# A change to a kernel

A Trainium2 kernel in raw Bass. Each change is traced through the code before it is run; then its result is given, and at the end why.

## The inputs

From the reference program:

~~~python
D_MODEL = 1024
BATCH = 1
SEQ = 128
DEPTH = 2
DEC_BATCH = 1
DEC_SEQ = 256
PAST_LEN = 128
GRID_W = 64
N_MIXERS = 2
N_RWKV_LAYERS = (DEPTH + 1) // 2
N_NA_LAYERS = DEPTH // 2
HEAD_DIM = 64
N_HEADS = D_MODEL // HEAD_DIM
DECAY_LORA = 64
ICLR_LORA = 64
GATE_LORA = 128
WIN_ROWS = 8
WIN_COLS = 16
N_GROUPS = 4
EXPERTS_PER_GROUP = 4
N_EXPERTS = N_GROUPS * EXPERTS_PER_GROUP
TOP_K_IN_GROUP = 2
D_EXPERT = 256
N_MOD = 6
NORM_EPS = 1e-6
GN_EPS = 64e-5
ATTN_BLOCK = 128
kernel_name = 'bidir_rwkv7_natten_hmoe_step'
~~~

The reference program's inputs, by name, type and shape:

~~~text
x_prompt: float32 [1, 128, 1024]
x_sample: float32 [1, 256, 1024]
c: float32 [1, 1024]
state_rwkv: float32 [1, 1, 2, 16, 64, 64]
cache_na_k: float32 [1, 1, 128, 16, 64]
cache_na_v: float32 [1, 1, 128, 16, 64]
c_ctx: float32 [1024]
norm_mix: float32 [2, 1024]
norm_ffn: float32 [2, 1024]
ada_w: float32 [2, 1024, 6144]
ada_b: float32 [2, 6144]
rwkv_mu: float32 [1, 6, 1024]
rwkv_w_r: float32 [1, 1024, 1024]
rwkv_w_k: float32 [1, 1024, 1024]
rwkv_w_v: float32 [1, 1024, 1024]
rwkv_w_o: float32 [1, 1024, 1024]
rwkv_w0: float32 [1, 2, 1024]
rwkv_w1: float32 [1, 2, 1024, 64]
rwkv_w2: float32 [1, 2, 64, 1024]
rwkv_a0: float32 [1, 2, 1024]
rwkv_a1: float32 [1, 2, 1024, 64]
rwkv_a2: float32 [1, 2, 64, 1024]
rwkv_g1: float32 [1, 1024, 128]
rwkv_g2: float32 [1, 128, 1024]
rwkv_k_k: float32 [1, 1024]
rwkv_k_a: float32 [1, 1024]
rwkv_r_k: float32 [1, 16, 64]
rwkv_lnx_g: float32 [1, 1024]
rwkv_lnx_b: float32 [1, 1024]
na_w_qkv: float32 [1, 1024, 3072]
na_w_o: float32 [1, 1024, 1024]
na_rpb: float32 [1, 16, 15, 31]
moe_w_grp: float32 [2, 1024, 4]
moe_b_grp: float32 [2, 4]
moe_w_exp: float32 [2, 1024, 16]
moe_b_exp: float32 [2, 16]
moe_w1: float32 [2, 16, 1024, 256]
moe_w3: float32 [2, 16, 1024, 256]
moe_w2: float32 [2, 16, 256, 1024]
final_norm: float32 [1024]
~~~

## The kernel

This version passes the check below. Parts that the changes do not touch are left out, as marked.

~~~python
from contextlib import ExitStack
import numpy as np
import concourse.bass as bass
from concourse import mybir
F32 = mybir.dt.float32
BF16 = mybir.dt.bfloat16
I32 = mybir.dt.int32
ALU = mybir.AluOpType
ACT = mybir.ActivationFunctionType
AX = mybir.AxisListType
P = 128
D = 1024
DC = D // P
CTX, LAT = 128, 256
T = CTX + LAT
NT = T // P
H, HD = 16, 64
NS = 6
PIECE = 2048
NE, DE = 16, 256
OVER = 2 * T // (P + 1)
BLOCKS = NE + OVER
# ... lines 23 to 26 left out
GRID, ROWS = 64, LAT // 64
# ... lines 28 to 33 left out
S_Y, S_PF, S_PB, S_AF, S_AB, S_R, S_K, S_V, S_NKK = range(9)
NSLAB = 9
def constants():
# ... lines 37 to 66 left out
    col = np.arange(GRID)
# ... lines 68 to 82 left out
        self.slab = sb("slab", [P, NSLAB, SLAB])
        self.ring = sb("ring", [P, NS, PIECE])
        self.ws = sb("ws", [P, 9984])
        self.ident = sb("ident", [P, P])
# ... lines 87 to 102 left out
        self.psum = ctx.enter_context(nc.psum_tensor("psum", [P, 8, 512], F32))
# ... lines 104 to 128 left out
    def whole(src, parts=DC):
# ... lines 130 to 170 left out
def load_piece(k, eng, n, first=0):
    if n >= len(k.plan) or k.plan[n] is None:
        return
    slot, before = n % NS, n - NS
# ... lines 175 to 179 left out
    for dst, src in k.plan[n](slot):
# ... lines 181 to 192 left out
def phase_inputs(k):
# ... lines 194 to 197 left out
    rows = [k.ws[0:n, 128 * i:128 * i + 128] for i, n in enumerate((128, 48, 96))]
# ... lines 199 to 266 left out
def phase_ada(k, layer):
    nc = k.nc
    first = k.taken
    k.taken += 24
    multiplied, copied, turned, added = (k.sem(f"ada{layer}_{n}") for n in ("multiplied", "copied", "turned", "added"))
    rows = k.ws[0:2, 0:48 * P]
    acc = k.psum[:, NS, 0:96]
    @k.block()
    def _(block):
# ... lines 276 to 308 left out
        def _(dve):
            dve.wait_ge(turned, 1)
            bias = k.vec[:, V_ADAB + 48 * layer:V_ADAB + 48 * layer + 48]
            nc.vector.tensor_tensor(k.mod[:], acc.rearrange("p (j s) -> p j s", s=2),
                                    bias.unsqueeze(2).to_broadcast([P, 48, 2]), ALU.add).then_inc(added, 1)
def phase_norm(k, name, x_slab, h_slab, tmp_slab, v_gain, mod_at):
# ... lines 315 to 323 left out
    def _(block):
        @block.scalar
        def _(act):
# ... lines 327 to 330 left out
            if mod_at is not None:
                for c in range(4, DC):
                    act.wait_ge(scaled, c - 3)
                    for s, (t0, t1) in enumerate(((0, CTX), (CTX, T))):
                        nc.scalar.activation(h[:, c, t0:t1], tmp[:, c, t0:t1], ACT.Identity,
                                             bias=k.mod[:, mod_at + c, s:s + 1], scale=gs[:, c, s:s + 1]).then_inc(out_act, 1)
# ... lines 337 to 365 left out
def phase_rwkv_project(k):
    nc = k.nc
    first = k.taken
# ... lines 369 to 374 left out
    r3, k3, v3 = k.act3(S_R), k.act3(S_K), k.tok3(S_V)
# ... lines 376 to 460 left out
def phase_rwkv_rates(k):
    nc = k.nc
    first = k.taken
# ... lines 464 to 472 left out
    norm2, norm, inverse = (k.ws[0:H, 2200 + T * i:2200 + T * i + T] for i in range(3))
    mid = [k.ws[:, 3356 + 24 * d:3356 + 24 * d + 24] for d in range(2)]
    state = k.ws[0:HD, 3410:3410 + 2 * D]
    k3, kk, sq = k.act3(S_K), k.act3(S_NKK), k.act3(S_AF)
# ... lines 477 to 480 left out
    def _(block):
        @block.tensor
        def _(pe):
            w = take_piece(k, pe, first)
            def outer(i, src):
                for d in range(2):
                    rows = slice(HD * d, HD * d + HD)
                    for c in range(DC):
                        o = 16 * i + 8 * d + c
                        if c >= 3:
                            pe.wait_ge(z_read, o - 2)
                        elif i:
                            pe.wait_ge(z_read, 8 * (2 * i + d - 1))
                        nc.tensor.matmul(z_bank(d, c), w[rows, D * i + c * P:D * i + c * P + P], src[rows, :],
                                         start=True, stop=True).then_inc(z_done, 1)
# ... lines 496 to 523 left out
        def _(act):
# ... lines 525 to 536 left out
            for d in range(2):
                dst = k.act3((S_AF, S_AB)[d])
                for c in range(DC):
                    act.wait_ge(z_done, 16 + 8 * d + c + 1)
                    nc.scalar.activation(dst[:, c, :], z_bank(d, c), ACT.Sigmoid,
                                         bias=k.vec[:, V_A0 + 8 * d + c:V_A0 + 8 * d + c + 1]).then_inc(z_read, 1)
# ... lines 543 to 581 left out
def phase_scan(k):
# ... lines 583 to 587 left out
    exp_ok, staged, rate_ok, ar_ok, tmp_ok, kb_ok = (pair(n) for n in ("exp_ok", "staged", "rate_ok", "ar_ok", "tmp_ok", "kb_ok"))
    a_done, a_ok, t_done, t_ok, x_done, x_ok, xt_done, xt_ok = (
        pair(n) for n in ("a_done", "a_ok", "t_done", "t_ok", "x_done", "x_ok", "xt_done", "xt_ok"))
    x_init, r_done, r_ok, u_done, u_ok, y_done, y_ok = (
        pair(n) for n in ("x_init", "r_done", "r_ok", "u_done", "u_ok", "y_done", "y_ok"))
    khat_ok, kt_done, kt_ok, s_done, s_copied, s_out, s_step, s_ok = (
# ... lines 594 to 599 left out
        n, after = TILE[step][d], TILE[min(step + 1, 2)][d]
# ... lines 601 to 636 left out
    def _(block):
        @block.tensor
        def _(pe):
            for step in range(3):
                with pe.Fori(0, 2) as half:
                    for odd in range(2):
                        q = 2 * half + odd
                        for d, b in enumerate(D2):
# ... lines 645 to 647 left out
                            for g in range(2):
                                for e in range(2):
                                    rows = slice(64 * e, 64 * e + 64)
# ... lines 651 to 686 left out
                        for d, b in enumerate(D2):
                            pe.wait_ge(staged[d], at(step, q, 2, 2))
                            pe.wait_ge(xt_ok[d], at(step, q, NL, NL))
                            for u in range(4):
                                e, c = u // 2, u % 2
                                rows = slice(64 * e, 64 * e + 64)
# ... lines 693 to 726 left out
                        for d, b in enumerate(D2):
                            if step < 2:
                                pe.wait_ge((s_copied, s_step)[step][d], (step + 1) * q + (step + 1))
                            for u in range(4):
                                e, c = u // 2, u % 2
                                rows = slice(64 * e, 64 * e + 64)
# ... lines 733 to 739 left out
        def _(act):
            def exps(d, q, n, odd):
# ... lines 742 to 744 left out
                ins = (exc, inc, inc) if d == 0 else (inc, exc, exc)
                for dst, src, sign in zip((ar[:, :, 0, :], ar[:, :, 1, :], kb[:, 0, :, :]), ins, (-1, -1, 1)):
                    nc.scalar.activation(dst, src, ACT.Exp, scale=DECAY * (sign if d == 0 else -sign)).then_inc(exp_ok[d], 1)
            for d in range(2):
                exps(d, 0, TILE[0][d], 0)
            for step in range(3):
                with act.Fori(0, 2) as half:
                    for odd in range(2):
# ... lines 753 to 756 left out
                        for l in range(NL):
                            for d, b in enumerate(D2):
                                act.wait_ge(xt_done[d], at(step, q, NL, l + 1))
                                if l == 0:
                                    nc.scalar.copy(b.xt, k.psum[:, b.bank + 2, :].rearrange("p (u t) -> p u t", u=4)).then_inc(xt_ok[d], 1)
# ... lines 762 to 764 left out
                        for d, b in enumerate(D2):
                            act.wait_ge(r_done[d], at(step, q, 1, 1))
                            nc.scalar.copy(b.r.rearrange("p (e c) n -> p e (c n)", e=2), k.psum[:, b.bank:b.bank + 2, 0:P]).then_inc(r_ok[d], 1)
                        if step < 2:
                            for d, b in enumerate(D2):
                                act.wait_ge(kt_done[d], at(step, q, 1, 1))
                                nc.scalar.copy(b.kt.rearrange("p g c f -> p (g c f)"), k.psum[:, b.bank + 3, :]).then_inc(kt_ok[d], 1)
                        for d, b in enumerate(D2):
                            act.wait_ge(u_done[d], at(step, q, 1, 1))
                            nc.scalar.copy(b.u.rearrange("p u n -> p (u n)"), k.psum[:, b.bank + 2, 0:256]).then_inc(u_ok[d], 1)
                        if step == 0:
                            for d, b in enumerate(D2):
                                act.wait_ge(s_done[d], at(step, q, 1, 1))
                                nc.scalar.copy(b.s_ctx[:, bass.ds(2 * q, 2), :].rearrange("p c n -> p (c n)"), k.psum[:, b.bank + 1, 0:P]).then_inc(s_copied[d], 1)
        @block.vector
        def _(dve):
            def scaled(d, q, n, odd, ahead, part):
# ... lines 782 to 785 left out
                if part == 0:
                    dve.wait_ge(exp_ok[d], 3 * ahead + 3)
                    nc.vector.tensor_tensor(ar[:, :, 0, :], ar[:, :, 0, :], nkk, ALU.mult).then_inc(ar_ok[d], 1)
                    nc.vector.tensor_tensor(ar[:, :, 1, :], ar[:, :, 1, :], r, ALU.mult).then_inc(ar_ok[d], 1)
                elif part == 1:
                    for c in range(2):
                        nc.vector.tensor_scalar(b.tmp[:, c, :], b.a[:, bass.ds(2 * q + c, 1), toks].squeeze(1),
                                                k.vec[:, bass.ds(2 * q + (V_KA + c), 1)], k.omka[:, bass.ds(2 * q + c, 1)],
                                                ALU.mult, ALU.add).then_inc(tmp_ok[d], 1)
                    dve.wait_ge(tmp_ok[d], 3 * ahead + 2)
                    nc.vector.tensor_tensor(b.tmp, b.tmp, key, ALU.mult).then_inc(tmp_ok[d], 1)
                else:
                    dve.wait_ge(rate_ok[d], ahead + 1)
                    nc.vector.scalar_tensor_tensor(kb[:, 1, :, :], b.rate, -1.0, kb[:, 0, :, :], ALU.mult, ALU.mult).then_inc(kb_ok[d], 1)
                    dve.wait_ge(tmp_ok[d], 3 * ahead + 3)
                    dve.wait_ge(kb_ok[d], 2 * ahead + 1)
# ... lines 802 to 808 left out
            for step in range(3):
                with dve.Fori(0, 2) as half:
                    for odd in range(2):
                        q = 2 * half + odd
                        for d, b in enumerate(D2):
                            for g, dst in enumerate((b.ak, b.ab)):
                                dve.wait_ge(a_done[d], at(step, q, 2, g + 1))
                                src = k.psum[:, b.bank + 2 * g:b.bank + 2 * g + 2, :].rearrange("p e (c g t) -> p (e c) g t", c=2, g=2)
                                dst = dst.rearrange("p e c g t -> p (e c) g t")
                                for part, cols in ((slice(0, P), b.late), (b.early, b.early)):
                                    mask = k.causal[part, d, :, cols].unsqueeze(1).to_broadcast([part.stop - part.start, 4, 2, 64])
                                    nc.vector.tensor_tensor(dst[part, :, :, cols], src[part, :, :, cols], mask, ALU.mult).then_inc(a_ok[d], 1)
                        for l in range(NL):
# ... lines 822 to 830 left out
                            for d, b in enumerate(D2):
# ... lines 832 to 840 left out
                                nc.vector.tensor_tensor(early, early, src, ALU.add).then_inc(x_ok[d], 1)
# ... lines 842 to 844 left out
                        if step == 1:
                            for d, b in enumerate(D2):
# ... lines 847 to 849 left out
                                dve.wait_ge(s_done[d], at(1, q, 1, 1))
                                nc.vector.tensor_tensor(b.s, b.s0, w_end, ALU.mult).then_inc(s_step[d], 1)
                                dve.wait_ge(s_step[d], 2 * q + 1)
                                nc.vector.tensor_tensor(b.s, b.s, k.psum[:, b.bank + 1, 0:P].rearrange("p (c n) -> p c n", c=2),
                                                        ALU.add).then_inc(s_step[d], 1)
                                dve.wait_ge(s_step[d], 2 * q + 2)
                                nc.vector.tensor_tensor(k.s0t[:, d, bass.ds(2 * q, 2), :], b.s, w_mid, ALU.mult).then_inc(s_ok[d], 1)
                        for d, b in enumerate(D2):
# ... lines 858 to 861 left out
                            for e in range(2):
                                rows = slice(64 * e, 64 * e + 64)
# ... lines 864 to 867 left out
                                else:
                                    nc.vector.tensor_tensor(y, y, src, ALU.add).then_inc(y_ok[d], 1)
        @block.gpsimd
        def _(pool):
# ... lines 872 to 878 left out
            for step in range(3):
                with pool.Fori(0, 2) as half:
                    for odd in range(2):
# ... lines 882 to 886 left out
                        for d, b in enumerate(D2):
                            n = TILE[step][d]
                            nc.gpsimd.tensor_copy(b.v.rearrange("p c e n -> p (c e n)"),
                                                  k.tok3(S_V)[:, n, bass.ds(256 * q, 256)]).then_inc(staged[d], 1)
                            if step == 2:
                                pool.wait_ge(s_ok[d], 4)
                            nc.gpsimd.tensor_copy(b.s0, k.s0t[:, d, bass.ds(2 * q, 2), :]).then_inc(staged[d], 1)
                        if step < 2:
                            for d, b in enumerate(D2):
# ... lines 896 to 898 left out
                                for g in range(2):
                                    nc.gpsimd.tensor_tensor(b.kbs[odd][:, g, :, :], b.kbs[odd][:, g, :, :], w_end, ALU.mult).then_inc(khat_ok[d], 1)
# ... lines 901 to 904 left out
        def _(sp):
            new = k.a["new_state"][0, 0]
            with sp.Fori(0, 4) as q:
                for d, b in enumerate(D2):
                    sp.wait_ge(s_copied[d], q + 1)
                    dst = new[d][bass.ds(4 * q, 4)]
                    for e in range(2):
                        sp.dma_start(dst.rearrange("(c e) i j -> e i c j", e=2)[e],
                                     b.s_ctx[64 * e:64 * e + 64, bass.ds(2 * q, 2), :]).then_inc(s_out[d], 16)
            for d in range(2):
                sp.wait_ge(s_out[d], 128)
def residual(k, dve, x, c, acc, gate_at, sem):
    for s, (t0, t1) in enumerate(((0, CTX), (CTX, T))):
        k.nc.vector.scalar_tensor_tensor(x[:, c, t0:t1], acc[:, t0:t1], k.mod[:, gate_at + c, s:s + 1], x[:, c, t0:t1],
                                         ALU.mult, ALU.add).then_inc(sem, 1)
def phase_rwkv_out(k):
    nc = k.nc
    first = k.taken
# ... lines 923 to 926 left out
    (block_in, cast_in, x_in, rates_sum, bonus_a, bonus_b, bonus_t, mean_done, less_mean, y_squared, var_done, var_eps, var_root,
     rstd_ok, bonus_done, bonus_read, vt_done, bonus_ok, rs_done, y_scaled, y_affine, y_bonus, g_done, y_gated, x_turned, x_read,
     o_done, o_read, omka2_ok) = (k.sem("post_" + n) for n in names)
# ... lines 930 to 934 left out
    af, ab, r3, k3, v3, xt, x = (k.act3(S_AF), k.act3(S_AB), k.act3(S_R), k.act3(S_K), k.tok3(S_V), k.tok3(S_NKK), k.act3(S_AB))
    @k.block()
    def _(block):
        @block.tensor
        def _(pe):
# ... lines 940 to 981 left out
            for o in range(DC):
# ... lines 983 to 992 left out
                last.then_inc(o_done, 1)
                k.used[first + 1 + o // 2] = (o_done, o + 1)
        @block.sync
        def _(sp):
# ... lines 997 to 999 left out
            sp.dma_start(k.ws[0:H, 1160:1160 + D], k.a["c_headcast"]).then_inc(cast_in, 16)
            prefetch(k, sp, first, first + 9)
        @block.gpsimd
        def _(pool):
            for g in range(4):
                nc.gpsimd.tensor_tensor(tb[:, 2 * g:2 * g + 2, :], af[:, 2 * g:2 * g + 2, :], ab[:, 2 * g:2 * g + 2, :], ALU.add).then_inc(rates_sum, 1)
        @block.scalar
        def _(act):
            for c in range(DC):
# ... lines 1009 to 1012 left out
                nc.scalar.copy(af[:, c, :], k.psum[:, 3 + c % 2, 0:T]).then_inc(bonus_read, 1)
            act.wait_ge(var_eps, 1)
            nc.scalar.activation(root, var, ACT.Sqrt).then_inc(var_root, 1)
            for c in range(DC):
                act.wait_ge(x_turned, c + 1)
                nc.scalar.copy(x[:, c, :], k.psum[:, 3 + c % 2, 0:T]).then_inc(x_read, 1)
# ... lines 1019 to 1023 left out
        def _(dve):
            nc.vector.tensor_scalar(omka2, k.omka[:], 2.0, None, ALU.mult).then_inc(omka2_ok, 1)
            dve.wait_ge(omka2_ok, 1)
            for c in range(DC):
                dve.wait_ge(mean_done, c + 1)
                nc.vector.scalar_tensor_tensor(y[:, c, :], k.psum[:, c % 2, 0:T], -1.0 / HD, y[:, c, :], ALU.mult, ALU.add).then_inc(less_mean, 1)
                dve.wait_ge(rates_sum, c // 2 + 1)
                nc.vector.tensor_scalar(tb[:, c, :], tb[:, c, :], k.vec[:, V_KA + c:V_KA + c + 1], omka2[:, c:c + 1],
                                        ALU.mult, ALU.add).then_inc(bonus_a, 1)
                dve.wait_ge(bonus_a, c + 1)
                nc.vector.tensor_tensor(tb[:, c, :], tb[:, c, :], k3[:, c, :], ALU.mult).then_inc(bonus_b, 1)
# ... lines 1035 to 1042 left out
            nc.vector.tensor_scalar(var, k.psum[0:H, 2, 0:T], 1.0 / HD, GN_EPS, ALU.mult, ALU.add).then_inc(var_eps, 1)
            dve.wait_ge(var_root, 1)
            nc.vector.reciprocal(rstd, root).then_inc(rstd_ok, 1)
            for c in range(DC + 1):
# ... lines 1047 to 1049 left out
                if c:
                    b = c - 1
                    dve.wait_ge(y_affine, b + 1)
                    nc.vector.tensor_tensor(y[:, b, :], y[:, b, :], af[:, b, :], ALU.add).then_inc(y_bonus, 1)
# ... lines 1054 to 1057 left out
            for o in range(DC):
                dve.wait_ge(o_done, o + 1)
                residual(k, dve, x, o, k.psum[:, 5 + o % 2, 0:T], 16, o_read)
def phase_router(k, layer, h_slab):
# ... lines 1062 to 1066 left out
    h, rows = k.act3(h_slab), k.tok3(S_R)
    w = k.ws[:, 0:DC * 20].rearrange("p (c n) -> p c n", c=DC)
    bias, order = k.ws[:, 160:180], k.ws[:, 180:192].rearrange("p (n j) -> p n j", n=NT)
    count = k.ws[:, 1024:1024 + P]
    token = k.ws[:, 1024 + P:1024 + P + NT]
    at = [192]
# ... lines 1073 to 1083 left out
    at[0] = 1200
# ... lines 1085 to 1094 left out
    def _(block):
        @block.sync
        def _(sp):
            for n, lo, hi in (("grp", 0, 4), ("exp", 4, 20)):
                sp.dma_start(w[:, :, lo:hi], a["moe_w_" + n][layer].rearrange("(c p) n -> p c n", p=P)).then_inc(w_in, 16)
                sp.dma_start(bias[:, lo:hi], a["moe_b_" + n][layer].partition_broadcast(P)).then_inc(b_in, 16)
            sp.dma_start(k.ws[:, 180:192], a["c_order"]).then_inc(b_in, 16)
            sp.dma_start(k.ws[:, 1024:1024 + P + NT], a["c_count"]).then_inc(b_in, 16)
            for n in range(NT):
                sp.wait_ge(rows_read, 2 * n + 2)
                sp.dma_start(a["h_rows"][P * n:P * n + P, :], rows[:, n, :]).then_inc(rows_out, 16)
# ... lines 1106 to 1134 left out
        def _(act):
            for i in range(2 * NT):
                act.wait_ge(rows_turned, i + 1)
                nc.scalar.copy(rows[:, i // 2, 512 * (i % 2):512 * (i % 2) + 512], k.psum[:, 3 + i % 4, :]).then_inc(rows_read, 1)
            act.wait_ge(step, 3)
            nc.scalar.activation(gexp, rel, ACT.Exp).then_inc(exps, 1)
            act.wait_ge(step, SECOND)
            nc.scalar.activation(e2, m2, ACT.Exp).then_inc(exps, 1)
# ... lines 1143 to 1146 left out
        def _(dve):
            n = [0]
            def then(ins):
                n[0] += 1
                ins.then_inc(step, 1)
# ... lines 1152 to 1179 left out
            nc.vector.tensor_tensor(both.rearrange("p (n e) -> p n e", n=NT), pick[:, 0], pick[:, 1], ALU.add).then_inc(chosen, 1)
# ... lines 1181 to 1186 left out
            total = k.psum[:, 7, 3 * NE:4 * NE]
            then(nc.vector.tensor_scalar(over, total, float(P) + 0.5, None, ALU.is_ge))
            then(nc.vector.tensor_scalar(over_at, total, 2.0 * P + 0.5, None, ALU.is_ge))
            then(nc.vector.tensor_tensor(over, over, over_at, ALU.add))
            then(nc.vector.tensor_tensor_scan(over_sum, over, over, 0.0, ALU.add, ALU.max))
# ... lines 1192 to 1194 left out
            then(nc.vector.tensor_reduce(found, flags, AX.X, ALU.add))
            then(nc.vector.tensor_scalar(k.overflow_expert[:], found, -1.0, None, ALU.add))
# ... lines 1197 to 1199 left out
            then(nc.vector.tensor_tensor(high, high, part, ALU.add))
            then(nc.vector.scalar_tensor_tensor(pos, high, -float(P), rank, ALU.mult, ALU.add))
            then(nc.vector.tensor_scalar(over_sum, over_at, NE - 1.0, None, ALU.add))
            then(nc.vector.tensor_tensor(over_sum, over_sum, count[:, 0:NE], ALU.subtract))
            then(nc.vector.tensor_tensor(blk, high, over_sum.unsqueeze(1).to_broadcast([P, NT, NE]), ALU.add))
            then(nc.vector.tensor_tensor(blk, blk, part, ALU.mult))
            then(nc.vector.tensor_tensor(blk, blk, count[:, 0:NE].unsqueeze(1).to_broadcast([P, NT, NE]), ALU.add))
            for src, dst in ((pos, pos_f), (blk, blk_f)):
                for i in range(2):
                    then(nc.vector.tensor_tensor(part, pick[:, i], src, ALU.mult))
                    then(nc.vector.tensor_reduce(dst[:, i], part, AX.X, ALU.add))
            pf, bf = pos_f.rearrange("p k n -> p (k n)"), blk_f.rearrange("p k n -> p (k n)")
            then(nc.vector.tensor_tensor(in_blk, count[:, 0:BLOCKS].unsqueeze(1).to_broadcast([P, 2 * NT, BLOCKS]),
                                         bf.unsqueeze(2).to_broadcast([P, 2 * NT, BLOCKS]), ALU.is_equal))
            for i in range(2):
                both_n = in_blk[:, NT * i:NT * i + NT, :]
                ins = nc.vector.tensor_tensor(both_n, both_n, token.unsqueeze(2).to_broadcast([P, NT, BLOCKS]), ALU.mult)
                if i:
                    ins.then_inc(placed, 1)
                else:
                    then(ins)
            nc.vector.tensor_tensor(in_pos, count.unsqueeze(1).to_broadcast([P, 2 * NT, P]),
                                    pf.unsqueeze(2).to_broadcast([P, 2 * NT, P]), ALU.is_equal).then_inc(placed, 1)
            then(nc.vector.scalar_tensor_tensor(slot_f.rearrange("p k n -> p (k n)"), bf, float(P), pf, ALU.mult, ALU.add))
            then(nc.vector.tensor_copy(k.slots[:], slot_f.rearrange("p k n -> p (k n)")))
            dve.wait_ge(listed, 1)
            then(nc.vector.tensor_copy(k.block_tokens[:], k.psum[:, 0, 0:BLOCKS]))
SECOND = 17
WEIGHT_AT = 1184
def phase_moe(k, layer):
    nc, a = k.nc, k.a
    first = k.taken
    k.taken += 66
    names = ("gathered0", "gathered1", "y_out0", "y_out1", "turned", "turn_read", "h_done", "silu_ok", "hid_ok", "y_done", "y_half0", "y_half1")
    gathered0, gathered1, y_out0, y_out1, turned, turn_read, h_done, silu_ok, hid_ok, y_done, y_half0, y_half1 = (
        k.sem(f"moe{layer}_{n}") for n in names)
    gathered, y_out = (gathered0, gathered1), (y_out0, y_out1)
    rows = [k.slab[:, S_R, D * i:D * i + D] for i in range(2)]
    cols_ = [k.slab[:, S_PF, D * i:D * i + D].rearrange("p (c s) -> p c s", c=DC) for i in range(2)]
    ys = [k.slab[:, S_PB, D * i:D * i + D] for i in range(2)]
    silu = [k.ws[:, 2048 + 256 * i:2304 + 256 * i].rearrange("p (f s) -> p f s", f=2) for i in range(2)]
    hid = [k.ws[:, 3072 + 256 * i:3328 + 256 * i].rearrange("p (f s) -> p f s", f=2) for i in range(2)]
    def w1_at(b):
        return 3 * b - 1 if b else 0
    def w3_at(b):
        return 3 * b if b else 1
    def w2_at(b):
        return 3 * b + 4 if b < BLOCKS - 1 else 3 * BLOCKS - 1
    LOOPS = (BLOCKS - 3) // 2
    @k.block()
    def _(block):
        @block.tensor
        def _(pe):
            def arrived(i, place):
                pe.wait_ge(k.ring_in[place % NS], i * 16 + k.arrival[first + place])
                return k.ring[:, place % NS, :]
            def turn(i, b):
                pe.wait_ge(gathered[b % 2], 16 * i + 16 * (b // 2 + 1))
                if b:
                    pe.wait_ge(turn_read, 4 * i + 2 * b)
                for c in range(DC):
                    last = nc.tensor.transpose(k.psum[:, c // 4, P * (c % 4):P * (c % 4) + P],
                                               rows[b % 2][:, P * c:P * c + P], k.ident[:])
                last.then_inc(turned, 1)
            def inner(i, b):
                w1, w3 = piece_cols(arrived(i, w1_at(b))), piece_cols(arrived(i, w3_at(b)))
                pe.wait_ge(turn_read, 4 * i + (2 * b + 2))
                if b >= 2:
                    pe.wait_ge(hid_ok, 2 * i + (b - 1))
                for j, w in enumerate((w1, w3)):
                    for f in range(2):
                        for c in range(DC):
                            last = nc.tensor.matmul(k.psum[:, 2 + b % 2, P * (2 * j + f):P * (2 * j + f) + P],
                                                    w[:, c, P * f:P * f + P], cols_[b % 2][:, c, :], start=c == 0, stop=c == DC - 1)
                last.then_inc(h_done, 1)
            def outer(i, b):
                w2 = arrived(i, w2_at(b)).rearrange("p (f n) -> p f n", f=2)
                pe.wait_ge(hid_ok, 2 * i + (b + 1))
                if b >= 2:
                    pe.wait_ge(y_half0, 2 * i + (b - 1))
                    pe.wait_ge(y_half1, 2 * i + (b - 1))
                for half in range(2):
                    for f in range(2):
                        last = nc.tensor.matmul(k.psum[:, 4 + 2 * (b % 2) + half, :], hid[b % 2][:, f, :],
                                                w2[:, f, 512 * half:512 * half + 512], start=f == 0, stop=f == 1)
                last.then_inc(y_done, 1)
            turn(0, 0)
            inner(0, 0)
            turn(0, 1)
            inner(0, 1)
            turn(0, 2)
            outer(0, 0)
            with pe.Fori(0, LOOPS) as i:
                inner(i, 2)
                turn(i, 3)
                outer(i, 1)
                inner(i, 3)
                turn(i, 4)
                outer(i, 2)
            inner(0, BLOCKS - 1)
            outer(0, BLOCKS - 2)
            outer(0, BLOCKS - 1)
            for b in range(BLOCKS):
                k.used[first + w1_at(b)] = k.used[first + w3_at(b)] = (h_done, b + 1)
                k.used[first + w2_at(b)] = (y_done, b + 1)
        @block.sync
        def _(sp):
            k.overflow = [sp.value_load(k.overflow_expert[0:1, j:j + 1], min_val=0, max_val=NE - 1) for j in range(OVER)]
            body = [(6, "moe_w3", 2, [(h_done, 1)]), (7, "moe_w2", 1, [(h_done, 1), (y_done, 0)]),
                    (8, "moe_w1", 3, [(h_done, 2)]), (9, "moe_w3", 3, [(h_done, 2)]),
                    (10, "moe_w2", 2, [(y_done, 1)]), (11, "moe_w1", 4, [(h_done, 3)])]
            with sp.Fori(0, 6) as i:
                for place, name, e, waits in body:
# ... lines 1313 to 1315 left out
                    src = a[name][layer][bass.ds(2 * i + e, 1)].rearrange("e r n -> (e r) n").rearrange("(c p) n -> p c n", p=P)
                    dst = k.ring[:, place % NS, :].rearrange("p (c n) -> p c n", c=2 if name == "moe_w2" else DC)
                    sp.dma_start(dst, src).then_inc(k.ring_in[place % NS], 16)
            prefetch(k, sp, first + 36, first + 66)
        @block.gpsimd
        def _(pool):
            def put(b):
                pool.wait_ge(y_half0, b + 1)
                pool.wait_ge(y_half1, b + 1)
                pool.dma_start(a["y_rows"][P * b:P * b + P, :], ys[b % 2]).then_inc(y_out[b % 2], 16)
            for b in range(BLOCKS):
                if b >= 2:
# ... lines 1328 to 1337 stand in the diff
        def _(act):
            def turn_out(i, b):
                act.wait_ge(turned, 2 * i + (b + 1))
                if b >= 2:
                    act.wait_ge(h_done, 2 * i + (b - 1))
                for g in range(2):
                    nc.scalar.copy(cols_[b % 2][:, 4 * g:4 * g + 4, :], k.psum[:, g, :].rearrange("p (c s) -> p c s", c=4)).then_inc(turn_read, 1)
            def gate(i, b):
                act.wait_ge(h_done, 2 * i + (b + 1))
                if b >= 2:
                    act.wait_ge(hid_ok, 2 * i + (b - 1))
                nc.scalar.activation(silu[b % 2], k.psum[:, 2 + b % 2, 0:2 * P].rearrange("p (f s) -> p f s", f=2),
                                     ACT.Silu).then_inc(silu_ok, 1)
            def store(i, b):
                act.wait_ge(y_done, 2 * i + (b + 1))
                if b >= 2:
                    act.wait_ge(y_out[b % 2], 16 * i + 16 * (b // 2))
                nc.scalar.copy(ys[b % 2][:, 0:512], k.psum[:, 4 + 2 * (b % 2), :]).then_inc(y_half0, 1)
            turn_out(0, 0)
            gate(0, 0)
            turn_out(0, 1)
            gate(0, 1)
            turn_out(0, 2)
            store(0, 0)
            with act.Fori(0, LOOPS) as i:
                gate(i, 2)
                turn_out(i, 3)
                store(i, 1)
                gate(i, 3)
                turn_out(i, 4)
                store(i, 2)
            gate(0, BLOCKS - 1)
            store(0, BLOCKS - 2)
            store(0, BLOCKS - 1)
        @block.vector
        def _(dve):
            def hidden(i, b):
                dve.wait_ge(silu_ok, 2 * i + (b + 1))
                if b >= 2:
                    dve.wait_ge(y_done, 2 * i + (b - 1))
                nc.vector.tensor_tensor(hid[b % 2], silu[b % 2], k.psum[:, 2 + b % 2, 2 * P:4 * P].rearrange("p (f s) -> p f s", f=2),
                                        ALU.mult).then_inc(hid_ok, 1)
            def store(i, b):
                dve.wait_ge(y_done, 2 * i + (b + 1))
                if b >= 2:
                    dve.wait_ge(y_out[b % 2], 16 * i + 16 * (b // 2))
                nc.vector.tensor_copy(ys[b % 2][:, 512:D], k.psum[:, 5 + 2 * (b % 2), :]).then_inc(y_half1, 1)
            hidden(0, 0)
            hidden(0, 1)
            store(0, 0)
            with dve.Fori(0, LOOPS) as i:
                hidden(i, 2)
                store(i, 1)
                hidden(i, 3)
                store(i, 2)
            hidden(0, BLOCKS - 1)
            store(0, BLOCKS - 2)
            store(0, BLOCKS - 1)
def phase_moe_out(k, layer, x_slab):
    nc, a = k.nc, k.a
    fetched = [k.sem(f"moe{layer}_fetched{n}") for n in range(NT)]
    weighed, summed, y_turned, x_added = (k.sem(f"moe{layer}_{n}") for n in ("weighed", "summed", "y_turned", "x_added"))
    got = [k.tok3(S_R), k.tok3(S_PF)]
    x = k.act3(x_slab)
    weight = k.ws[:, WEIGHT_AT:WEIGHT_AT + 2 * NT].rearrange("p (k n) -> p k n", k=2)
    @k.block()
    def _(block):
        @block.gpsimd
        def _(pool):
            for n in range(NT):
                for i in range(2):
                    nc.gpsimd.indirect_dma_start(got[i][:, n, :], None, a["y_rows"],
                                                 bass.IndirectOffsetOnAxis(ap=k.slots[:, NT * i + n:NT * i + n + 1], axis=0)).then_inc(fetched[n], 16)
        @block.tensor
        def _(pe):
            for n in range(NT):
                pe.wait_ge(summed, n + 1)
                for c in range(DC):
                    last = nc.tensor.transpose(k.psum[:, c, P * n:P * n + P], got[1][:, n, P * c:P * c + P], k.ident[:])
# ... lines 1417 to 1419 left out
        def _(dve):
            for n in range(NT):
# ... lines 1422 to 1424 left out
                nc.vector.scalar_tensor_tensor(got[1][:, n, :], got[1][:, n, :], weight[:, 1, n:n + 1], got[0][:, n, :],
                                               ALU.mult, ALU.add).then_inc(summed, 1)
# ... lines 1427 to 1429 left out
def phase_qkv(k):
    nc, a = k.nc, k.a
    first = k.taken
# ... lines 1433 to 1438 left out
    h, q3, k3, v3 = k.act3(S_Y), k.act3(S_PF), k.act3(S_PB), k.tok3(S_V)
    new_k = k.ws[:, 0:D]
    pad = k.ws[0:H, 1024:1024 + 15 * P].rearrange("h (r n) -> h r n", r=15)
    cap = k.ws[:, 3000:3064]
    MID = GRID - WIN_C
    slabs = k.slab[:, S_R:S_K + 1, :].rearrange("p s n -> p (s n)")
    bias = slabs[:, 0:H * 6 * GRID].rearrange("p (h e n) -> p h e n", h=H, e=6)
    k_tok, v_tok = k.slab[:, S_NKK, 0:D], k.slab[:, S_NKK, D:2 * D]
    kc = k.slab[:, S_NKK, 2 * D:3 * D].rearrange("p (c t) -> p c t", c=DC)
# ... lines 1448 to 1450 left out
    def _(block):
        @block.tensor
        def _(pe):
            o = 0
            for j in range(12):
# ... lines 1456 to 1467 left out
                if j == 8:
                    pe.wait_ge(read_out, 16)
                    for c in range(DC):
                        last = nc.tensor.transpose(k.psum[:, 6 + c // 4, P * (c % 4):P * (c % 4) + P], k3[:, c, 0:CTX], k.ident[:])
# ... lines 1472 to 1474 left out
            for c in range(DC):
                last = nc.tensor.transpose(k.psum[:, 6 + c // 4, P * (c % 4):P * (c % 4) + P], k_tok[:, P * c:P * c + P], k.ident[:])
            last.then_inc(kc_done, 1)
        @block.sync
        def _(sp):
# ... lines 1480 to 1485 left out
            sp.dma_start(a["new_v"][0, 0].rearrange("t h d -> t (h d)"), v3[:, 0, :]).then_inc(stored, 16)
            sp.wait_ge(stored, 32)
        @block.scalar
        def _(act):
# ... lines 1490 to 1495 left out
            for half in range(2):
                for e in range(6):
                    row = e + 5 - half
                    src = bass.AP(tensor=a["scratch"].tensor, offset=row * P, ap=[[1, GRID], [15 * P, H], [1, GRID]])
                    act.dma_start(bias[64 * half:64 * half + 64, :, e, :], src).then_inc(bias_in, 16)
            for o in range(28):
                act.wait_ge(proj, o + 1)
                if o < 8:
                    nc.scalar.mul(q3[:, o, CTX:T].rearrange("p (r n) -> p r n", n=GRID),
                                  bank(o)[:, CTX:T].rearrange("p (r n) -> p r n", n=GRID)[:, :, ::-1], HD ** -0.5).then_inc(q_lat, 1)
                    nc.scalar.mul(q3[:, o, 0:CTX], bank(o)[:, 0:CTX], HD ** -0.5).then_inc(read_out, 1)
                elif o < 16:
                    nc.scalar.copy(k3[:, o - 8, :], bank(o)[:, 0:T]).then_inc(read_out, 1)
                else:
                    j, n = divmod(o - 16, NT)
                    nc.scalar.copy(v3[:, n, 256 * j:256 * j + 256], bank(o)[:, 0:256]).then_inc(read_out, 1)
        @block.vector
        def _(dve):
            nc.vector.memset(k.ws[0:H, 1024:1024 + 15 * P], 0.0).then_inc(padded, 1)
# ... lines 1515 to 1518 left out
            for g in range(4):
                part = bias[:, 4 * g:4 * g + 4].rearrange("p h e n -> p (h e) n")
                nc.vector.tensor_tensor(part, part, cap.unsqueeze(1).to_broadcast([P, 24, GRID]), ALU.min).then_inc(capped, 1)
            dve.wait_ge(kc_done, 1)
            nc.vector.tensor_copy(kc.rearrange("p c t -> p (c t)").rearrange("p (b n) -> p b n", b=2), k.psum[:, 6:8, :]).then_inc(kc_ok, 1)
def phase_attention(k):
    nc = k.nc
    staged, s_done, s_ok, m_ok, e_ok, pt_done, pt_ok, o_done, r_ok, o_ok = (
        k.sem("att_" + n) for n in ("staged", "s_done", "s_ok", "m_ok", "e_ok", "pt_done", "pt_ok", "o_done", "r_ok", "o_ok"))
    q3, k3, v3, o3 = k.act3(S_PF), k.act3(S_PB), k.tok3(S_V), k.tok3(S_AF)
    slabs = k.slab[:, S_R:S_K + 1, :].rearrange("p s n -> p (s n)")
# ... lines 1530 to 1624 stand in the diff
    k.taken += 6
    o_turned, o_read, done, added = (k.sem("na_out_" + n) for n in ("turned", "read", "done", "added"))
    o3, ot, x = k.tok3(S_AF), k.act3(S_Y), k.act3(S_AB)
    @k.block()
    def _(block):
        @block.tensor
        def _(pe):
            for c in range(DC):
                if c >= 4:
                    pe.wait_ge(o_read, 2 * (c - 3))
                for n in range(NT):
                    last = nc.tensor.transpose(k.psum[:, c % 4, P * n:P * n + P], o3[:, n, P * c:P * c + P], k.ident[:])
# ... lines 1637 to 1652 left out
        def _(act):
            for c in range(DC):
                act.wait_ge(o_turned, c + 1)
                nc.scalar.copy(ot[:, c, 0:CTX], k.psum[:, c % 4, 0:CTX]).then_inc(o_read, 1)
                nc.scalar.copy(ot[:, c, CTX:T].rearrange("p (r n) -> p r n", n=GRID),
                               k.psum[:, c % 4, CTX:T].rearrange("p (r n) -> p r n", n=GRID)[:, :, ::-1]).then_inc(o_read, 1)
# ... lines 1659 to 1663 left out
def phase_store(k, y_slab, out_slab):
    nc = k.nc
    turned, read_out, stored = (k.sem("store_" + n) for n in ("turned", "read", "stored"))
    y, out = k.act3(y_slab), k.tok3(out_slab)
    @k.block()
    def _(block):
        @block.tensor
        def _(pe):
            for n in range(NT):
                for g in range(2):
                    for c in range(4):
                        last = nc.tensor.transpose(k.psum[:, 2 * n + g, P * c:P * c + P], y[:, 4 * g + c, P * n:P * n + P], k.ident[:])
                    last.then_inc(turned, 1)
        @block.vector
        def _(dve):
            for n in range(NT):
                for g in range(2):
                    dve.wait_ge(turned, 2 * n + g + 1)
                    nc.vector.tensor_copy(out[:, n, 512 * g:512 * g + 512], k.psum[:, 2 * n + g, :]).then_inc(read_out, 1)
        @block.sync
        def _(sp):
            for n in range(NT):
                sp.wait_ge(read_out, 2 * n + 2)
                dst = k.a["y_prompt"][0] if n == 0 else k.a["y_sample"][0, P * (n - 1):P * n, :]
                sp.dma_start(dst, out[:, n, :]).then_inc(stored, 16)
# ... lines 1689 to 1744 left out
~~~

## The check

Each version is built for the chip and then run in the instruction-level simulator with its race detector on. The run must end, and the outputs must be finite and agree with the reference within bounds. A version can fail by a data race, a semaphore race, a deadlock, NaN or inf, wrong values, a read of memory that it has not written, or a refusal by the build. The simulator fills memory that was never written with NaN and refuses most reads of bytes that still belong to an earlier tile. The race detector takes semaphore waits and drains, with what follows from them, as order. Queue order serves between TensorE's matmuls and transposes, except in the row-tile case below; on another engine it does not order a compute instruction's write after an earlier compute instruction's read, whatever the distance. It also counts as data races, when nothing orders them, two engines on one PSUM bank and 32-partition quadrant, reads included; two matmuls from different row tiles of one tiling mode into one bank and quadrant; and two Pool instructions in which different Q7 cores both read or both write the same 16 partitions, the cores being counted from each operand's start partition. A wait on an engine's compute instruction covers its earlier compute instructions. Most reads of SBUF or PSUM bytes last written under another tensor's name are refused, padding included.

## Change 1, to the kernel above

~~~diff
--- before.py
+++ after.py
@@ -1328,10 +1328,10 @@
                     pool.wait_ge(turned, b - 1)
                 nc.gpsimd.indirect_dma_start(rows[b % 2], None, a["h_rows"],
                                              bass.IndirectOffsetOnAxis(ap=k.block_tokens[:, b:b + 1], axis=0)).then_inc(gathered[b % 2], 16)
-                if b >= 2:
-                    put(b - 2)
-            put(BLOCKS - 2)
-            put(BLOCKS - 1)
+                if b >= 4:
+                    put(b - 4)
+            for b in range(BLOCKS - 4, BLOCKS):
+                put(b)
             pool.wait_ge(y_out0, 16 * ((BLOCKS + 1) // 2))
             pool.wait_ge(y_out1, 16 * (BLOCKS // 2))
         @block.scalar
@@ -1530,95 +1530,127 @@
     bias = slabs[:, 0:H * 6 * GRID].rearrange("p (h n) -> p h n", h=H)
     v_ctx = k.slab[:, S_NKK, D:2 * D]
     kc = k.slab[:, S_NKK, 2 * D:3 * D].rearrange("p (c t) -> p c t", c=DC)
-    qs, ks, kcs = k.ws[:, 0:T], k.ws[:, T:2 * T], k.ws[:, 2 * T:2 * T + P]
     LK = LAT + CTX
     UNITS = [(e, n) for n in (1, 2, 0) for e in range(2)]
+    PASSES = H // 2
+    sets = [[k.ws[:, at + lo:at + hi] for lo, hi in ((0, T), (T, 2 * T), (2 * T, 2 * T + P))] for at in (0, 6600)]
     probs = [k.ws[:, 1024 + LK * i:1024 + LK * i + (LK if n else CTX)] for i, (e, n) in enumerate(UNITS)]
     turned = [k.ws[:, 4096 + LK * i:4096 + LK * i + (LK if n else CTX)] for i, (e, n) in enumerate(UNITS)]
     neg_max, total, inverse = (k.ws[:, 8000 + 8 * i:8006 + 8 * i] for i in range(3))
-    def score_bank(i):
-        return k.psum[:, i, :]
+    def passes(eng, one):
+        one(0, 0, first=True)
+        with eng.Fori(0, PASSES // 2 - 1) as half:
+            for odd in (1, 0):
+                one(2 * half + (2 - odd), odd)
+        one(PASSES - 1, 1, last=True)
+    def ahead(c, i):
+        return (c, i + 3) if i < 3 else (c + 1, i - 3)
     @k.block()
     def _(block):
-        def values(pe, c, i):
-            e, n = UNITS[i]
-            pe.wait_ge(pt_ok, 6 * c + (i + 1))
-            out = k.psum[:, i, 448:512]
-            col = 64 * e
-            if n:
-                src = [v3[:, 1, bass.ds(P * c + col, 64)], v3[:, 2, bass.ds(P * c + col, 64)], v_ctx[:, bass.ds(P * c + col, 64)]]
-            else:
-                src = [v3[:, 0, bass.ds(P * c + col, 64)]]
-            for j, v in enumerate(src):
-                last = nc.tensor.matmul(out, turned[i][:, P * j:P * j + P], v, start=j == 0, stop=j == len(src) - 1)
-            last.then_inc(o_done, 1)
-        def turn(act, c, i):
-            act.wait_ge(pt_done, 6 * c + (i + 1))
-            nc.scalar.copy(turned[i], k.psum[:, 6 + i % 2, 0:LK if UNITS[i][1] else CTX]).then_inc(pt_ok, 1)
         @block.tensor
         def _(pe):
-            with pe.Fori(0, H // 2) as c:
-                pe.wait_ge(staged, 3 * c + 3)
+            def scores(c, odd, i):
+                e, n = UNITS[i]
+                qs, ks, kcs = sets[odd]
+                rows = slice(64 * e, 64 * e + 64)
+                if i == 0:
+                    pe.wait_ge(staged, 3 * c + 3)
+                q, out = qs[rows, P * n:P * n + P], k.psum[:, i, :]
+                if n:
+                    nc.tensor.matmul(out[:, 0:LAT], q, ks[rows, CTX:T], start=True, stop=True)
+                    nc.tensor.matmul(out[:, LAT:LK], q, kcs[rows, :], start=True, stop=True).then_inc(s_done, 1)
+                else:
+                    nc.tensor.matmul(out[:, 0:CTX], q, ks[rows, 0:CTX], start=True, stop=True).then_inc(s_done, 1)
+            def values(c, i):
+                e, n = UNITS[i]
+                pe.wait_ge(pt_ok, 6 * c + (i + 1))
+                out = k.psum[:, i, 448:512]
+                tiles = [v3[:, 1], v3[:, 2], v_ctx] if n else [v3[:, 0]]
+                for j, v in enumerate(tiles):
+                    last = nc.tensor.matmul(out, turned[i][:, P * j:P * j + P], v[:, bass.ds(P * c + 64 * e, 64)],
+                                            start=j == 0, stop=j == len(tiles) - 1)
+                last.then_inc(o_done, 1)
+            def one(c, odd, first=False, last=False):
                 for i, (e, n) in enumerate(UNITS):
-                    rows = slice(64 * e, 64 * e + 64)
-                    pe.wait_ge(o_ok, 6 * c)
-                    q = qs[rows, P * n:P * n + P]
-                    if n:
-                        nc.tensor.matmul(score_bank(i)[:, 0:LAT], q, ks[rows, CTX:T], start=True, stop=True)
-                        nc.tensor.matmul(score_bank(i)[:, LAT:LK], q, kcs[rows, :], start=True, stop=True).then_inc(s_done, 1)
-                    else:
-                        nc.tensor.matmul(score_bank(i)[:, 0:CTX], q, ks[rows, 0:CTX], start=True, stop=True).then_inc(s_done, 1)
-                for i, (e, n) in enumerate(UNITS):
-                    tiles = 3 if n else 1
                     pe.wait_ge(e_ok, 6 * c + (i + 1))
-                    pe.wait_ge(pt_ok, 6 * c + max(i - 1, 0))
-                    for j in range(tiles):
-                        last = nc.tensor.transpose(k.psum[:, 6 + i % 2, P * j:P * j + P], probs[i][:, P * j:P * j + P], k.ident[:])
-                    last.then_inc(pt_done, 1)
+                    if not first or i >= 2:
+                        pe.wait_ge(pt_ok, 6 * c + (i - 1))
+                    for j in range(3 if n else 1):
+                        ins = nc.tensor.transpose(k.psum[:, 6 + i % 2, P * j:P * j + P], probs[i][:, P * j:P * j + P], k.ident[:])
+                    ins.then_inc(pt_done, 1)
                     if i:
-                        values(pe, c, i - 1)
-                values(pe, c, 5)
+                        values(c, i - 1)
+                    elif not first:
+                        values(c - 1, 5)
+                    if i >= 3:
+                        pe.wait_ge(o_ok, 6 * c + (i - 2))
+                    if i < 3 or not last:
+                        scores(ahead(c, i)[0], odd if i < 3 else 1 - odd, ahead(c, i)[1])
+                if last:
+                    values(c, 5)
+            for i in range(3):
+                scores(0, 0, i)
+            passes(pe, one)
         @block.gpsimd
         def _(pool):
-            with pool.Fori(0, H // 2) as c:
-                pool.wait_ge(s_done, 6 * c)
-                for dst, src in ((qs, q3), (ks, k3), (kcs, kc)):
+            def stage(c, odd):
+                for dst, src in zip(sets[odd], (q3, k3, kc)):
                     nc.gpsimd.tensor_copy(dst, src[:, bass.ds(c, 1), :].squeeze(1)).then_inc(staged, 1)
+            stage(0, 0)
+            stage(1, 1)
+            with pool.Fori(0, PASSES // 2 - 1) as half:
+                for odd in range(2):
+                    pool.wait_ge(s_done, 12 * half + (6 * odd + 6))
+                    stage(2 * half + (2 + odd), odd)
         @block.scalar
         def _(act):
-            with act.Fori(0, H // 2) as c:
+            def exponents(c, i):
+                act.wait_ge(m_ok, 6 * c + (i + 1))
+                src = probs[i] if UNITS[i][1] else k.psum[:, i, 0:CTX]
+                nc.scalar.activation(probs[i], src, ACT.Exp, bias=neg_max[:, i:i + 1], accum_out=total[:, i:i + 1]).then_inc(e_ok, 1)
+            def one(c, odd, first=False, last=False):
                 for i, (e, n) in enumerate(UNITS):
-                    act.wait_ge(m_ok, 6 * c + (i + 1))
-                    src = probs[i] if n else score_bank(i)[:, 0:CTX]
-                    if not n:
-                        act.wait_ge(pt_done, 6 * c)
-                    nc.scalar.activation(probs[i], src, ACT.Exp, bias=neg_max[:, i:i + 1], accum_out=total[:, i:i + 1]).then_inc(e_ok, 1)
-                    if i:
-                        turn(act, c, i - 1)
-                turn(act, c, 5)
+                    act.wait_ge(pt_done, 6 * c + (i + 1))
+                    nc.scalar.copy(turned[i], k.psum[:, 6 + i % 2, 0:LK if n else CTX]).then_inc(pt_ok, 1)
+                    if i < 3 or not last:
+                        exponents(*ahead(c, i))
+            for i in range(3):
+                exponents(0, i)
+            passes(act, one)
         @block.vector
         def _(dve):
-            with dve.Fori(0, H // 2) as c:
-                for i, (e, n) in enumerate(UNITS):
-                    dve.wait_ge(s_done, 6 * c + (i + 1))
-                    if n:
-                        lo = GRID * (2 - 2 * (n - 1))
-                        nc.vector.tensor_tensor(probs[i][:, 0:LAT], score_bank(i)[:, 0:LAT],
-                                                bias[:, bass.ds(2 * c + e, 1), lo:lo + LAT].squeeze(1), ALU.add).then_inc(s_ok, 1)
-                        nc.vector.tensor_copy(probs[i][:, LAT:LK], score_bank(i)[:, LAT:LK]).then_inc(s_ok, 1)
-                        dve.wait_ge(s_ok, 8 * c + (2 * i + 2))
-                        src = probs[i]
-                    else:
-                        src = score_bank(i)[:, 0:CTX]
-                    nc.vector.tensor_reduce(neg_max[:, i:i + 1], src, AX.X, ALU.max, negate=True).then_inc(m_ok, 1)
-                for i, (e, n) in enumerate(UNITS):
+            def maxima(c, i):
+                e, n = UNITS[i]
+                src = k.psum[:, i, :]
+                dve.wait_ge(s_done, 6 * c + (i + 1))
+                if n:
+                    lo = GRID * (2 - 2 * (n - 1))
+                    nc.vector.tensor_tensor(probs[i][:, 0:LAT], src[:, 0:LAT],
+                                            bias[:, bass.ds(2 * c + e, 1), lo:lo + LAT].squeeze(1), ALU.add).then_inc(s_ok, 1)
+                    nc.vector.tensor_copy(probs[i][:, LAT:LK], src[:, LAT:LK]).then_inc(s_ok, 1)
+                    dve.wait_ge(s_ok, 8 * c + (2 * i + 2))
+                nc.vector.tensor_reduce(neg_max[:, i:i + 1], probs[i] if n else src[:, 0:CTX], AX.X, ALU.max, negate=True).then_inc(m_ok, 1)
+            def normalise(c, i):
+                e, n = UNITS[i]
+                dve.wait_ge(o_done, 6 * c + (i + 1))
+                dve.wait_ge(r_ok, 6 * c + (i + 1))
+                nc.vector.tensor_scalar(o3[:, n, bass.ds(P * c + 64 * e, 64)], k.psum[:, i, 448:512], inverse[:, i:i + 1],
+                                        None, ALU.mult).then_inc(o_ok, 1)
+            def one(c, odd, first=False, last=False):
+                for i in range(len(UNITS)):
+                    if i:
+                        normalise(c, i - 1)
+                    elif not first:
+                        normalise(c - 1, 5)
                     dve.wait_ge(e_ok, 6 * c + (i + 1))
                     nc.vector.reciprocal(inverse[:, i:i + 1], total[:, i:i + 1]).then_inc(r_ok, 1)
-                for i, (e, n) in enumerate(UNITS):
-                    dve.wait_ge(o_done, 6 * c + (i + 1))
-                    dve.wait_ge(r_ok, 6 * c + (i + 1))
-                    nc.vector.tensor_scalar(o3[:, n, bass.ds(P * c + 64 * e, 64)], k.psum[:, i, 448:512], inverse[:, i:i + 1],
-                                            None, ALU.mult).then_inc(o_ok, 1)
+                    if i < 3 or not last:
+                        maxima(*ahead(c, i))
+                if last:
+                    normalise(c, 5)
+            for i in range(3):
+                maxima(0, i)
+            passes(dve, one)
 def phase_na_out(k):
     nc = k.nc
     first = k.taken
~~~

### Trace

1. Hunks in order.
- MoE Pool loop: `put(b - 2)` becomes `put(b - 4)`, and the tail puts BLOCKS-4..BLOCKS-1. Touches `ys`, `y_rows`, `y_half0/1`, `y_out0/1`.
- Attention set-up: one staging set becomes two, at columns 0 and 6600 of `k.ws`. `passes` and `ahead` are new.
- PE: scores run three units ahead, with values one unit behind. Banks 0-5 hold scores and outputs, 6-7 transposes. `o_ok` is waited on only for i>=3.
- Pool: two sets are staged, and restaging waits on `s_done`.
- Act: copies to `turned` interleave with `exponents`; the wait on `pt_done` before units 4 and 5 is gone.
- DVE: `normalise`, reciprocal and `maxima` are interleaved.

2. MoE counts. OVER = 768//129 = 5, so BLOCKS = 21. The loop puts 0..16 (b=4..20) and the tail puts 17..20. Even blocks give 11 puts, odd 10, matching the unchanged final waits.

3. Does the longer lag deadlock? `store(2)` on Act waits `y_out[0]` >= 16, which is put(0), now issued after gather 4. Gather 4 needs `turned` >= 3, turn(2), which on PE comes before outer(0) and needs only gathers 0..2 and turn_out(1). Gather 5 needs turn(3), behind outer(0); turn_out(2) precedes store(0) on Act. In general gather b needs turn(b-2), whose `turn_read` wait needs turn_out(b-3). That sits behind store(b-6), which waits put(b-8); put(b-5) is already issued by then. put(b-4) needs store(b-4), outer(b-4), which PE runs right after turn(b-2), and put(b-6), already issued. At the tail put(17) has all gathers behind it, and put(19) needs store(19), which needs put(17). No cycle.

4. Do two puts share `y_out[b%2]` in flight? put(b+2) waits for both halves of store(b+2), and each store waited for put(b) to complete, so the counts stay exact. `ys` is rewritten only after that wait.

5. Space in `ws` (9984 columns): set 0 is 0..896, probs 1024..3072, turned 4096..6144, set 1 is 6600..7496, statistics 8000..8022. No overlap.

6. `passes`: PASSES = 8. one(0,0); half=0 gives c=1 (odd 1), c=2 (odd 0); half=1 gives 3, 4; half=2 gives 5, 6; then one(7,1,last). Set index equals c%2. `scores(..., odd if i < 3 else 1 - odd, ...)` follows that. Largest `bias` index: c=7, e=1, 15 of 16.

7. Staging. stage(2,0) waits `s_done` >= 6: all six scores of pass 0 have read set 0. stage(3,1) waits 12. PE waits `staged` >= 3c+3 at unit 0. For c=2, one(1) i=3 waits 9; Pool needs s_done 6, reached at one(0) i=2. No cycle. All Pool operands start at partition 0, so cores keep their own partitions.

8. Banks 6/7: transposes (c,i) wait `pt_ok` >= 6c+i-1, which is the copy of two units earlier. For i=0 this is 6c-1, copy (c-1,4); i=1 gives 6c, copy (c-1,5). The skipped waits are the first two overall. Closed.

9. Banks 0-2: scores(c+1,i-3) waits `o_ok` >= 6c+i-2, which is exactly normalise(c,i-3). Closed.

10. Banks 3-5 have no `o_ok` wait for scores(c,i+3). Could normalise(c-1,3) still be reading bank 3 at one(c), i=0? Just before, `values(c - 1, 5)` waits `pt_ok` >= 6c, Act's copy (c-1,5). Earlier on Act at i=4, `exponents(c,1)` waited `m_ok` >= 6c+2, which is maxima(c,1). DVE runs normalise(c-1,3) at i=4 before that maxima, and a wait on an engine's compute instruction covers its earlier compute instructions. Ordered.
 For bank 4 (i=1), values(c,0) waits pt_ok 6c+1, copy (c,0), after exponents(c,2), after maxima(c,2), after normalise(c-1,4). For bank 5 (i=2), pt_ok 6c+2, after exponents(c,3), after maxima(c,3), after normalise(c-1,5). All three hold, each with the last event only just covered.

11. Collisions inside a pass: values(c,i) write columns 448:512 of bank i after `e_ok` 6c+i+1, so DVE's scan and Act's read of banks 4 and 5 are finished. Each bank takes scores from one e only (i%2), hence one row tile; the full-array values are separated by e_ok and by steps 9-10. The PSUM page says TensorE from two row tiles into one bank collide; here none meet. `start=True` clears bits while no other group is open in the bank.

12. `probs`: maxima(c+1,i) overwrites it after `s_done` of scores(c+1,i), which PE issues after transposes (c,i). For units 4 and 5 Act writes after `m_ok`, hence after that s_done, hence after transposes (c-1,4/5). The removed `pt_done` wait is therefore implied. `turned[i]`: copy (c,i) waits transposes (c,i), which follow values(c-1,i); for i=5, values(c-1,5) stands in one(c) i=0. Good.

13. DVE write after its own read, which queue order does not cover: `inverse[0]` is rewritten by reciprocal(c+1,0), after `e_ok` 6c+7. That exponent waited maxima(c+1,0), issued at one(c) i=3, after normalise(c,0) at i=1. For unit 3, maxima(c+1,3) follows normalise(c,3). Unit 5: maxima(c+1,5) at i=2, normalise(c,5) at i=0 of the same pass. Ordered for every unit.
 `neg_max`: maxima(c,3) at one(c) i=0 follows the wait for e_ok 6c+1, above exponent (c-1,3). `total`: exponent (c,3) follows maxima(c,3), which follows reciprocal(c-1,3). `s_ok`: units 0-3 add two each, in order, 8 a pass; `8 * c + (2 * i + 2)` fits.

14. Deadlock in attention, one(c). PE i=0 needs exponent (c,0), done during the previous pass. DVE at i=0 needs values(c-1,5) and scores(c,3), both PE i=0. Act's exponents(c,3) needs maxima(c,3). PE i=3 needs exponent (c,3) and o_ok 6c+1, normalise(c,0), needing values(c,0) from PE i=1. DVE before it needs scores(c,3). PE i=5 needs o_ok 6c+3, normalise(c,2), needing values(c,2) from PE i=3 and scores(c,5) from i=2. Every dependency points backward. In the last pass scores and maxima for i>=3 are skipped, and values and normalise (7,5) close it.

15. Operand forms: `v3[:, 1]` then a dynamic slice names the same columns as before. `c - 1` on a loop expression is new in the printed lines; its smallest value is 0 and `6 * c + (i - 1)` is at least 5 in the loop. The Trainium skill does not say more on this.

16. Forecast: a pass. The riskiest new access is scores(c,3) into bank 3 without an `o_ok` wait; `pe.wait_ge(pt_ok, 6 * c + (i + 1))` in values(c-1,5) closes it through Act's `m_ok` wait. The residual doubt is the builder's handling of the new loop expressions.

Verdict before the run: it passes the check (chance of passing: 88 in 100).

### Result

The version failed with a data race.

~~~text
RaceCondition: Single-core race (core 0)
WRITE(slab) without proper synchronization with prior op READ(slab) that updates moe0_y_out1 to 16, but this WRITE only waited on moe0_y_out1 >= 0 since its last clear or decrement (114 increments before that are not counted). The prior op is SDMA packets on SWDGE queue 0 (qPoolDynamic) engines 0,1,2,3,4,5,6,7,8,9,10,11,12,13,14,15 (#7 on engine 0).
Prior Instruction I-8118 :  PL DMACopy wait:S[moe0_y_half1]>=2 out=[dt.float32@y_rows_set+131072:[[1024, 128], [1, 1024]]] in=[dt.float32@slab_set+7216:[[27864, 128], [1, 1024]]] queue=qPoolDynamic mode=Copy oob_is_err=True cce_op=AluOpType.bypass single_packet=False ant_dge_precooked=False  update:S[moe0_y_out1]+=16
Current Instruction I-8332 : DVE TensorCopy wait:S[moe0_y_done]>=R[DVE_tmp_8329] out=[dt.float32@slab_set+7728:[[27864, 128], [1, 512]]] in=[dt.float32@psum_set+3584:[[4096, 128], [1, 512]]]  update:S[moe0_y_half1]++1
~~~

## Trying a fix

The message sets `put(1)`, reading `ys[1]` (slab 7216), against DVE's `store` writing its upper half (7728) from bank 7 (psum 3584). The register in its `y_done` wait places it in the loop: `store(i, 1)`, block 2i+1. Static b is 1, so `if b >= 2` skips the `y_out` wait, hence `moe0_y_out1 >= 0`. Block 3 overwrites `ys[1]` at i=1. Before, `put(1)` preceded gathers 4 and 5; outer(3) follows turn(5), which waits for gather 5, whose ring writes follow `put(1)`'s reads. `put(b - 4)` issues `put(1)` after gather 5, removing that cover. The repair here makes odd stores wait for 16·i on `y_out1`, on Act as well, which writes the lower half. That keeps the four-block lag. PE's `outer(i, 1)` also skips its waits, but `turn_read` and `hid_ok` cover both stores.

~~~diff
--- before.py
+++ after.py
@@ -1351,5 +1351,5 @@
             def store(i, b):
                 act.wait_ge(y_done, 2 * i + (b + 1))
-                if b >= 2:
+                if b:
                     act.wait_ge(y_out[b % 2], 16 * i + 16 * (b // 2))
                 nc.scalar.copy(ys[b % 2][:, 0:512], k.psum[:, 4 + 2 * (b % 2), :]).then_inc(y_half0, 1)
@@ -1380,5 +1380,5 @@
             def store(i, b):
                 dve.wait_ge(y_done, 2 * i + (b + 1))
-                if b >= 2:
+                if b:
                     dve.wait_ge(y_out[b % 2], 16 * i + 16 * (b // 2))
                 nc.vector.tensor_copy(ys[b % 2][:, 512:D], k.psum[:, 5 + 2 * (b % 2), :]).then_inc(y_half1, 1)
~~~

Block 2i+1 now waits for 16·i: zero for block 1, `put(1)` for block 3. `put(3)` waits for both halves of store(3), so odd puts never share the semaphore in flight. No cycle appears: put(m-2) needs gather m+2, which needs turn(m), and PE issues that before outer(m-2). Tail counts stay 144 and 160. The remaining risk is a second fault in the rewritten attention, which the first message stopped short of; its waits recount as closed. Chance of passing: 87 in 100.

The patched version passed the check.

The run confirms that the added waits on Act and DVE remove the reported race and that nothing else in the checked run fails, attention included; the patched version was not run on a chip. The patch cures the fault and keeps the four-block lag. The guard in `outer(i, 1)` could be mended the same way, though other waits cover it.

## Why change 1 failed

Within one ring a later packet's write comes after an earlier packet's read, but the completion of a gather issued before a put says nothing about that put's reads. The DMA page of the Trainium skill adds that SWDGE posts its increments from all 16 engines, so the full `gathered` count covers whatever each ring read earlier. That protected `ys[1]` until the put moved behind the gather. A chip could be harmed: the copy may overwrite rows the DMA still has to read (not run).

The trace in hindsight. Step 4 went wrong: "each store waited for put(b)" and "`ys` is rewritten only after that wait". It took the guard to test the block number, but `b` is the Python argument, and both Act and DVE loops print `store(i, 1)` below `if b >= 2:`. Running i = 1 by hand shows the missing wait. Step 3 has the same error where it lets store(b-6) wait put(b-8), and again where put(b-4), through store(b-4), is said to need put(b-6): inside the loop that holds only for the calls with argument 2, the even blocks.

The check then left is which gather completion ordered each odd put before the rewrite, and whether that gather is still issued after the put. Step 16's riskiest access, in the attention phase, was not what the message reports; the race stood in the first hunk, and the patched version leaves the attention hunk as it was and passes.

To carry over. When a DMA that reads a buffer is moved behind other DMAs on its queue, find each rewrite of that buffer that has no wait of its own on the read, for instance because a Python guard on a literal loop argument skips it, and check whether the completion of one of those other DMAs was what ordered it.
